# A change to a kernel

A Trainium2 kernel in Tile. Each change is traced through the code before it is run; then its result is given, and at the end why.

## The inputs

From the reference program:

~~~python
D_MODEL = 1024
BATCH = 1
SEQ = 512
DEPTH = 2
SSD_HEADS = 8
SSD_HEAD_DIM = 64
SSD_INNER = SSD_HEADS * SSD_HEAD_DIM
SSD_GROUPS = 2
SSD_STATE = 64
SSD_CONV = 5
SSD_CHUNK = 128
SSD_CONV_CH = SSD_INNER + 2 * SSD_GROUPS * SSD_STATE
S5_GROUP_CH = 16
S5_GROUPS = 24
S5_WIDTH = S5_GROUPS * S5_GROUP_CH
S5_STATE = 64
S5_MAX_RE = -1e-4
RET_HEADS = 8
RET_HEAD_DIM = 64
RET_WIDTH = RET_HEADS * RET_HEAD_DIM
RET_CHUNK = 128
ROPE_BASE = 10000.0
N_BRANCH = 3
D_FF = 2816
EPS = 1e-6
IN_PROJ_SIZES = (SSD_INNER, SSD_CONV_CH, 2 * SSD_HEADS, S5_WIDTH,
                 RET_WIDTH, RET_WIDTH, RET_WIDTH, RET_WIDTH, N_BRANCH * D_MODEL)
D_IN_PROJ = sum(IN_PROJ_SIZES)
kernel_name = 'hybrid_ssd_s5_retention_macaron_encoder'
~~~

The reference program's inputs, by name, type and shape:

~~~text
x: float32 [1, 512, 1024]
ffn1_norm: float32 [2, 1024]
ffn1_w_gate: float32 [2, 1024, 2816]
ffn1_w_up: float32 [2, 1024, 2816]
ffn1_w_down: float32 [2, 2816, 1024]
mix_norm: float32 [2, 1024]
w_in: float32 [2, 1024, 6800]
b_gate: float32 [2, 3072]
ssd_conv_w: float32 [2, 5, 768]
ssd_conv_b: float32 [2, 768]
ssd_dt_bias: float32 [2, 2, 8]
ssd_a_log: float32 [2, 2, 8]
ssd_d: float32 [2, 8]
ssd_norm: float32 [2, 512]
w_br_ssd: float32 [2, 512, 1024]
s5_lam_re: float32 [2, 2, 24, 64]
s5_lam_im: float32 [2, 2, 24, 64]
s5_log_step: float32 [2, 2, 24]
s5_b_re: float32 [2, 24, 64, 16]
s5_b_im: float32 [2, 24, 64, 16]
s5_c_re: float32 [2, 2, 24, 16, 64]
s5_c_im: float32 [2, 2, 24, 16, 64]
s5_d: float32 [2, 24, 16]
s5_glu_wv: float32 [2, 384, 384]
s5_glu_wg: float32 [2, 384, 384]
w_br_s5: float32 [2, 384, 1024]
ret_norm: float32 [2, 512]
w_br_ret: float32 [2, 512, 1024]
w_out: float32 [2, 1024, 1024]
ffn2_norm: float32 [2, 1024]
ffn2_w_gate: float32 [2, 1024, 2816]
ffn2_w_up: float32 [2, 1024, 2816]
ffn2_w_down: float32 [2, 2816, 1024]
final_norm: float32 [1024]
~~~

## The kernel

This version passes the check below. Parts that the changes do not touch are left out, as marked.

~~~python
import math
from contextlib import ExitStack
import numpy as np
import concourse.bass as bass
import concourse.tile as tile
from concourse import mybir
from concourse._compat import with_exitstack
F32 = mybir.dt.float32
F32R = mybir.dt.float32r
I32 = mybir.dt.int32
AF = mybir.ActivationFunctionType
ALU = mybir.AluOpType
AX = mybir.AxisListType
PSUM = bass.MemoryType.PSUM
P = 128
D = 1024
KD = D // P
S = 512
NT = S // P
FF = 2816
EPS = 1e-6
# ... lines 22 to 28 stand in the diff
NC = S // CH
C_ID, C_UI, C_LS, C_LI, C_US = 0, 128, 256, 384, 512
C_COS = 640
C_SIN = C_COS + 128
C_KD = C_SIN + 128
C_GAM = C_KD + 16
C_E16 = C_GAM + 8
C_N = C_E16 + 16
# ... lines 37 to 62 left out
M_MI, M_MO, M_MT, M_CF, M_RT, M_N = 0, 1024, 2048, 2560, 2816, 3328
V_N1, V_MX, V_N2, V_FN, V_BG, V_CB = 0, 16, 32, 48, 56, 104
W_CW, W_S5D = 0, 60
class Core:
    def __init__(self, ctx, tc, consts):
        self.tc, self.nc = tc, tc.nc
        nc = self.nc
        self.c1 = ctx.enter_context(tc.tile_pool(name="c1", bufs=1))
        self.wp = ctx.enter_context(tc.tile_pool(name="wp", bufs=3))
        self.tp = ctx.enter_context(tc.tile_pool(name="tp", bufs=2))
        self.ps = ctx.enter_context(tc.tile_pool(name="ps", bufs=4, space=PSUM))
        self.dr = ctx.enter_context(tc.tile_pool(name="dr", bufs=2, space=bass.MemoryType.DRAM))
# ... lines 75 to 87 left out
        self.hh = [None] * KD
        self.hl = [None] * KD
        self.x = [self.c1.tile([P, S], F32, name=f"x{k}") for k in range(KD)]
        self.nmh = self.c1.tile([P, 64], F32, name="nmh")
        nc.vector.memset(self.nmh, -0.5)
    def bank(self, tag="mm"):
        return self.ps.tile([P, 512], F32, tag=tag, name=f"ps_{tag}", bufs=3 if tag == "mm" else 5)
    def wload(self, src, nk, n):
        nc = self.nc
        st = self.wp.tile([P, 1024], F32, tag="wst", name="wst")
        sv = st[:, :nk * n]
        nc.sync.dma_start(sv.rearrange("p (k n) -> p k n", k=nk), src.rearrange("(k p) n -> p k n", p=P))
        hi = self.wp.tile([P, 1024], F32R, tag="whi", name="whi")
        lo = self.wp.tile([P, 1024], F32R, tag="wlo", name="wlo")
        nc.scalar.activation(hi[:, :nk * n], sv, AF.Copy)
        nc.vector.tensor_tensor(lo[:, :nk * n], sv, hi[:, :nk * n].bitcast(F32), ALU.subtract)
        return (hi[:, :nk * n].rearrange("p (k n) -> p k n", k=nk),
                lo[:, :nk * n].rearrange("p (k n) -> p k n", k=nk))
    def mm3(self, out, lh, ll, rh, rl, first, last):
        mm = self.nc.tensor.matmul
        mm(out, lh, rh, start=first, stop=False)
        mm(out, lh, rl, start=False, stop=False)
        mm(out, ll, rh, start=False, stop=last)
    def split(self, hi, lo, src, eng=None):
        self.nc.scalar.activation(hi, src, AF.Copy)
        (eng or self.nc.vector).tensor_tensor(lo, src, hi.bitcast(F32), ALU.subtract)
    def norm_k(self, k, gcol):
        nc = self.nc
        x = self.x[k]
        self.hh[k] = self.c1.tile([P, S], F32R, tag=f"hh{k}", name=f"hh{k}")
        self.hl[k] = self.c1.tile([P, S], F32R, tag=f"hl{k}", name=f"hl{k}")
# ... lines 119 to 128 left out
    def norm_fin(self):
# ... lines 130 to 133 left out
        pb = self.bank("sm")
# ... lines 135 to 147 left out
        self.rbc = self.c1.tile([P, S], F32, tag="rbc", name="rbc")
        nc.vector.tensor_copy(self.rbc, pr)
    def ffn(self, ap, wg, wu, wd, after, side=iter(())):
        nc = self.nc
        blocks = ((0, 10), (10, 22))
        for bi, (m0, m1) in enumerate(blocks):
# ... lines 154 to 177 left out
            nk = (m1 - m0) // 2
            for d in range(KD):
                pd = self.bank()
                for q in range(2):
                    r0 = (m0 + q * nk) * P
                    wh, wl = self.wload(wd[r0:r0 + nk * P, d * P:(d + 1) * P], nk, P)
# ... lines 184 to 191 left out
        with self.tc.high_priority(offset=-LAG):
            next(side, None)
    def load_x(self, x, ap):
# ... lines 195 to 200 left out
        for k in range(KD):
            pb = self.bank("sm")
# ... lines 203 to 205 left out
    def load_vecs(self, i):
# ... lines 207 to 224 left out
        for v, o, n in ((v1, self.vec, 116), (v2, self.vec2, 76)):
            pb = self.bank("sm")
# ... lines 227 to 230 left out
    def store_out(self, out, ap):
# ... lines 232 to 235 left out
        for t in range(NT):
            o = ap.tile([P, D], F32, tag="o", name="o", bufs=2)
            for h in range(2):
                pb = self.bank("sm")
# ... lines 240 to 243 left out
    def proj_td(self, w, c0, n):
# ... lines 245 to 247 left out
        nk = min(KD, 1024 // n)
        ws = [self.wload(w[kc * P:(kc + nk) * P, c0:c0 + n], nk, n) for kc in range(0, KD, nk)]
        for t in range(NT):
            tc_ = slice(t * P, (t + 1) * P)
            for k in range(KD):
                wh, wl = ws[k // nk]
# ... lines 254 to 256 left out
    def proj_dt(self, w, c0):
        pb = self.bank()
        wh, wl = self.wload(w[:, c0:c0 + P], KD, P)
        for k in range(KD):
            self.mm3(pb, wh[:, k], wl[:, k], self.hh[k], self.hl[k], k == 0, k == KD - 1)
        return pb
# ... lines 263 to 266 left out
    def bc(self, ap, shape):
        return ap.to_broadcast(shape)
    def retention(self, w, L, bh, bl, mid=lambda: None):
        nc = self.nc
        con = self.con
        with self.tc.tile_pool(name="ret", bufs=2) as rp:
            for hg in range(2):
# ... lines 274 to 286 left out
                for t in range(NT):
                    kr = self.rotary(rp, kv[t], t)
                    kd = rp.tile([P, 4, 2, 64], F32, tag="kd", name="kd", bufs=1)
                    dec = con[:, C_KD + 8 * hg:C_KD + 8 * hg + 8].rearrange("p (h d) -> p h d", d=2)
                    nc.vector.tensor_tensor(kd, self.bc(kr.rearrange("p (h e) -> p h e", h=4).unsqueeze(2), [P, 4, 2, 64]),
                                            self.bc(dec.unsqueeze(3), [P, 4, 2, 64]), ALU.mult)
                    pb = self.bank("sm")
# ... lines 294 to 302 left out
                st = rp.tile([P, NT, 256], F32, tag="st", name="st", bufs=1)
# ... lines 304 to 317 left out
                for t in range(NT):
                    tc_ = slice(t * P, (t + 1) * P)
# ... lines 320 to 328 left out
                    for h in range(4):
                        o = 64 * (h % 2)
                        nc.tensor.matmul(psc[h % 2][:, (h // 2) * P:(h // 2 + 1) * P], kT[o:o + 64, h // 2, tc_],
# ... lines 332 to 337 left out
                    py = self.bank("sm")
                    for h in range(4):
                        hs = slice(h * 64, (h + 1) * 64)
                        nc.tensor.matmul(py[:, hs], pm[:, h * P:(h + 1) * P], v[:, t, hs], start=True, stop=False)
                        nc.tensor.matmul(py[:, hs], qdT[:, h * P:(h + 1) * P], st[:, t, hs], start=False, stop=True)
                    y2 = rp.tile([P, 256], F32, tag="y2", name="y2")
                    nc.scalar.activation(y2, py[:, :256], AF.Square)
                    ss = rp.tile([P, 4], F32, tag="ss", name="ss")
                    nc.vector.tensor_reduce(ss, y2.rearrange("p (h e) -> p h e", h=4), AX.X, ALU.add)
                    nc.vector.tensor_scalar(ss, ss, 1.0 / 64, EPS, ALU.mult, ALU.add)
                    rs = rp.tile([P, 4], F32, tag="rs", name="rs")
                    nc.gpsimd.tensor_tensor(rs, ss, self.nmh[:, :4], ALU.pow)
                    y = rp.tile([P, 256], F32, tag="y", name="y")
                    nc.vector.tensor_tensor(y.rearrange("p (h e) -> p h e", h=4),
                                            py[:, :256].rearrange("p (h e) -> p h e", h=4),
                                            self.bc(rs.unsqueeze(2), [P, 4, 64]), ALU.mult)
                    nc.gpsimd.tensor_tensor(y, y, sg[:, t], ALU.mult)
                    self.to_branch(y, 2, bh[2 * hg:], bl[2 * hg:], t, 68 + 4 * L + 2 * hg)
    def rotary(self, rp, pv, t, twice=False):
        nc = self.nc
        raw = rp.tile([P, 4, 2, 32], F32, tag="raw", name="raw")
        nc.scalar.activation(raw.rearrange("p h a e -> p (h a e)"), pv, AF.Copy, scale=self.rtd[:, t:t + 1])
        m = rp.tile([P, 2, 4, 32], F32, tag="rotm", name="rotm")
        c = rp.tile([P, 2, 4, 32], F32, tag="rotc", name="rotc")
        cs = self.bc(self.con[:, C_COS + 32 * t:C_COS + 32 * t + 32].unsqueeze(1), [P, 4, 32])
        sn = self.bc(self.con[:, C_SIN + 32 * t:C_SIN + 32 * t + 32].unsqueeze(1), [P, 4, 32])
# ... lines 364 to 368 left out
        for a, op in ((0, ALU.subtract), (1, ALU.add)):
            nc.vector.tensor_tensor(o[:, :, :, a], self.bc(c[:, a].unsqueeze(2), [P, 4, w, 32]),
                                    self.bc(m[:, a].unsqueeze(2), [P, 4, w, 32]), op)
        return o.rearrange("p h w a e -> p (h w a e)")
    def to_branch(self, y, n, bh, bl, t, gcol):
        nc = self.nc
        pb = self.bank("sm")
        for j in range(n):
            nc.tensor.transpose(pb[:, j * P:(j + 1) * P], y[:, j * P:(j + 1) * P], self.id)
        for j in range(n):
            g = self.vec2[:, gcol + j:gcol + j + 1]
            src, hi = pb[:, j * P:(j + 1) * P], bh[j][:, t * P:(t + 1) * P]
            nc.scalar.activation(hi, src, AF.Copy, scale=g)
            nc.vector.scalar_tensor_tensor(bl[j][:, t * P:(t + 1) * P], src, g, hi.bitcast(F32), ALU.mult, ALU.subtract)
# ... lines 383 to 401 left out
    def softplus(self, pool, x, n, tag):
# ... lines 403 to 410 left out
        v.tensor_tensor(e, e, d, ALU.mult)
        v.tensor_tensor(d, e, e, ALU.mult)
        s = pool.tile([P, n], F32, tag=tag + "s", name="sp_s")
        v.tensor_scalar(s, d, 1.0 / 17.0, None, ALU.mult)
        for f in (15.0, 13.0, 11.0, 9.0, 7.0, 5.0, 3.0):
            v.scalar_tensor_tensor(s, s, 1.0 / f, d, ALU.add, ALU.mult)
        v.scalar_tensor_tensor(s, s, 1.0, e, ALU.add, ALU.mult)
# ... lines 418 to 424 stand in the diff
        ui, li = con[:, C_UI:C_UI + P], con[:, C_LI:C_LI + P]
        with self.tc.tile_pool(name="ssd", bufs=1) as sp:
            dtb = self.row_bc(sp, i["ssd_dt_bias"][L].rearrange("d h -> (d h)"), 16, "dtb")
            alb = self.row_bc(sp, i["ssd_a_log"][L].rearrange("d h -> (d h)"), 16, "alb")
            dsk = self.row_bc(sp, i["ssd_d"][L], 8, "dsk")
            wst = sp.tile([P, KD, 16], F32, name="dtw")
            nc.sync.dma_start(wst, w[:, DT0:DT0 + 16].rearrange("(k p) n -> p k n", p=P))
            wdt = sp.tile([P, KD, 32], F32R, name="dtw2")
            self.split(wdt[:, :, 0:16], wdt[:, :, 16:32], wst)
            pdt = self.bank("sm")
            for k in range(KD):
                nc.tensor.matmul(pdt[:32], wdt[:, k], self.hh[k], start=k == 0, stop=False)
                nc.tensor.matmul(pdt[:16], wdt[:, k, 0:16], self.hl[k], start=False, stop=k == KD - 1)
            dts = sp.tile([32, S], F32, tag="y", name="dts", bufs=3)
            nc.scalar.activation(dts, pdt[:32], AF.Copy)
            ptd = self.bank("sm")
# ... lines 441 to 451 left out
            nc.vector.scalar_tensor_tensor(da, dt.rearrange("p (t d) -> p t d", d=16), -1.0,
                                           self.bc(a.unsqueeze(1), [P, NT, 16]), ALU.mult, ALU.mult)
# ... lines 454 to 457 left out
            pd = self.bank("sm")
            daf = da.rearrange("p t d -> p (t d)")
            for j, m in enumerate((con[:, C_LS:C_LS + P], con[:, C_US:C_US + P], ui, li, self.ones)):
                nc.tensor.matmul(pd[:, 64 * j:64 * j + 64], m, daf, start=True, stop=True)
            dec = sp.tile([P, 5, NT, 2, 8], F32, name="dec")
            nc.scalar.activation(dec.rearrange("p j t d h -> p (j t d h)"), pd[:, :320], AF.Exp)
            dt4 = dt.rearrange("p (t d h) -> p t d h", d=2, h=8)
            wds = sp.tile([P, NT, 2, 8], F32, name="wds")
            tot = sp.tile([P, NT, 2, 4], F32, name="tot")
            for d in range(2):
# ... lines 468 to 480 stand in the diff
                acc = sp.tile([P, S], F32, tag="y", name="cacc", bufs=3)
                wc = [self.vec2[:, W_CW + 30 * L + 6 * j + c:W_CW + 30 * L + 6 * j + c + 1] for j in range(5)]
                nc.scalar.activation(acc, pad[:, 0:S], AF.Copy, scale=wc[0])
                for j in range(1, 5):
                    nc.vector.scalar_tensor_tensor(acc, pad[:, j:j + S], wc[j], acc, ALU.mult, ALU.add)
                o = bT if c == 4 else cT if c == 5 else acc
                nc.scalar.activation(o, acc, AF.Silu, bias=self.vec[:, V_CB + 6 * L + c:V_CB + 6 * L + c + 1])
                if c < 5:
                    pt = self.bank("sm")
                    for t in range(NT):
# ... lines 491 to 501 stand in the diff
                    for g in range(2):
                        nc.tensor.matmul(pst[64 * g:64 * g + 64, :256], btd[:, t, 64 * g:64 * g + 64],
# ... lines 504 to 514 stand in the diff
                for t in range(NT):
# ... lines 516 to 521 stand in the diff
                                     start=True, stop=True)
                gm = sp.tile([P, 2, 2, P], F32, tag="gm", name="gm")
                for g in range(2):
                    for d, m in ((0, ui), (1, li)):
# ... lines 526 to 580 stand in the diff
                yield from self.s5_params(i, L, keep, sp, sd)
            pet, pot, bb, ct, m8, cd = self.s5k
            with self.tc.tile_pool(name="s5q", bufs=1) as bp:
                for b in range(NB):
                    yield from self.s5_mats(L, b, bp, m8, pet, pot, bb, ct, cd, sd)
    def s5_params(self, i, L, keep, sp, sd):
        nc = self.nc
        v = nc.vector
        tt, ts_, stt = v.tensor_tensor, v.tensor_scalar, v.scalar_tensor_tensor
        n = GRP
# ... lines 591 to 593 left out
        for nm in ("s5_lam_re", "s5_lam_im"):
            raw = sp.tile([n, 2, 64], F32, tag="lraw", name="lraw", bufs=2)
            nc.scalar.dma_start(raw, i[nm][L].rearrange("d g p -> g d p"))
            pb = self.bank("sm")
            nc.tensor.transpose(pb[:, :n], raw.rearrange("g d p -> g (d p)"), self.id[:n, :n])
            o = new(nm)
            v.tensor_copy(o, pb[:, :n])
            lam.append(o)
# ... lines 602 to 635 left out
        hs = new("hs")
        nc.scalar.activation(u[:, 0], nr_, AF.Sin, bias=hp)
        nc.scalar.activation(u[:, 1], r, AF.Sin)
        nc.scalar.activation(hs, r, AF.Sin, scale=0.5)
        nr = new("nr")
        tt(nr, em, u[:, 0], ALU.mult)
        tt(hs, hs, hs, ALU.mult)
        stt(nr, hs, -2.0, nr, ALU.mult, ALU.add)
# ... lines 644 to 648 left out
        den, t1, t2 = new("den"), new("t1"), new("t2")
# ... lines 650 to 656 left out
        tt(t2, lbi, li, ALU.mult)
        tt(t1, t1, t2, ALU.add)
        tt(cf[:, 0], t1, den, ALU.mult)
        tt(t1, lbi, lr, ALU.mult)
        tt(t2, nr, li, ALU.mult)
        tt(t1, t1, t2, ALU.subtract)
# ... lines 663 to 673 left out
        def pair(t, *ix):
            return t[(slice(None), 0) + ix], t[(slice(None), 1) + ix]
        for a0, a1, b in ((1, 2, 1), (1, 3, 2), (1, 5, 4)):
            bb = pair(pw, slice(b, b + 1))
            m = a1 - a0
            cmul(pair(pw, slice(a0 + b, a1 + b)), pair(pw, slice(a0, a1)),
                 tuple(self.bc(q, [P, m, n]) for q in bb), [m, n], v, f"cm{m}")
# ... lines 681 to 685 left out
        gp = nc.gpsimd
        with self.tc.tile_pool(name="s5r", bufs=1) as rp:
            rt = rp.tile([P, 2, n, NC], F32, tag="rt", name="rt")
# ... lines 689 to 693 left out
            gp.memset(rt[:, 0, :, 0:1], 1.0)
            gp.memset(rt[:, 1, :, 0:1], 0.0)
            half = 1
            while half < NC:
                step_ = n if half < 32 else n // 2
                for q0 in range(0, n, step_):
                    q = slice(q0, q0 + step_)
                    bb = tuple(self.bc(e[:, q].unsqueeze(2), [P, step_, half]) for e in pair(base))
                    cmul(pair(rt, q, slice(half, 2 * half)), pair(rt, q, slice(0, half)), bb,
                         [step_, half], gp, "cmr", rp)
                    if half >= 4:
                        yield
                if 2 * half < NC:
                    nb = sp.tile([P, 2, n], F32, tag="ubr", name="ubr", bufs=2)
                    cmul(pair(nb), pair(base), pair(base), [n], gp, "cmur")
                    base = nb
                half *= 2
            for q0 in range(0, n, n // 4):
                q = slice(q0, q0 + n // 4)
                n2 = rp.tile([P, n // 4, NC], F32, tag="cmr", name="n2")
                n3 = rp.tile([P, n // 4, NC], F32, tag="cmrz", name="n3")
                gp.tensor_tensor(n2, rt[:, 0, q], rt[:, 0, q], ALU.mult)
                gp.tensor_tensor(n3, rt[:, 1, q], rt[:, 1, q], ALU.mult)
                gp.tensor_tensor(n2, n2, n3, ALU.add)
                v.tensor_scalar(n2, n2, -0.5, 1.5, ALU.mult, ALU.add)
                gp.tensor_tensor(rt[:, 0, q], rt[:, 0, q], n2, ALU.mult)
                gp.tensor_tensor(rt[:, 1, q], rt[:, 1, q], n2, ALU.mult)
                yield
            for b in range(NB):
                nc.sync.dma_start(sd[b, :, M_RT:M_RT + 512].rearrange("p (r g c) -> p r g c", r=2, g=GB),
# ... lines 724 to 734 left out
        with self.tc.tile_pool(name="s5c", bufs=1) as qp:
            bb = keep.tile([P, 2, n, 16], F32, tag="bb", name="bb")
            braw = qp.tile([P, 2, n, 16], F32, tag="braw", name="braw")
            for ri, nm in enumerate(("s5_b_re", "s5_b_im")):
                for d in range(2):
                    nc.scalar.dma_start(braw[64 * d:64 * d + 64, ri], i[nm][L].rearrange("g p i -> p g i"))
            cmul(pair(bb), pair(braw), tuple(self.bc(q.unsqueeze(2), [P, n, 16]) for q in pair(cf)), [n, 16], v, "cmb", qp)
            ct = keep.tile([P, 2, n * 16], F32, tag="ct", name="ct")
            for ri, nm in enumerate(("s5_c_re", "s5_c_im")):
                craw = qp.tile([P, 3, 2, 64], F32, tag="craw", name="craw")
                for d in range(2):
                    nc.scalar.dma_start(craw[:, :, d], i[nm][L, d].rearrange("(b g) o p -> (g o) b p", b=3))
                pb = self.bank("sm")
                for b in range(3):
                    nc.tensor.transpose(pb[:, b * P:(b + 1) * P], craw[:, b].rearrange("x d p -> x (d p)"), self.id)
                nc.scalar.activation(ct[:, ri], pb[:, :384], AF.Copy, scale=1.0 if ri == 0 else -1.0)
        cd = keep.tile([P, 2, GB * 80], F32, name="cd")
# ... lines 752 to 777 stand in the diff
                for g in range(GB):
                    p0 = 64 * (b % 2) + 16 * g
                    nc.sync.dma_start(yt[p0:p0 + 16, b // 2],
                                      yd[b, :, g * NC:(g + 1) * NC].rearrange("(t o) c -> o t c", o=16))
            yh = sp.tile([P, 3, S], F32R, name="yh")
            yl = sp.tile([P, 3, S], F32R, name="yl")
            for k in range(3):
                self.split(yh[:, k], yl[:, k], yt[:, k].rearrange("p s c -> p (s c)"))
            for m in range(3):
                pp = []
                for nm in ("s5_glu_wg", "s5_glu_wv"):
                    wh, wl = self.wload(i[nm][L][:, m * P:(m + 1) * P], 3, P)
                    pb = self.bank()
                    for k in range(3):
                        self.mm3(pb, wh[:, k], wl[:, k], yh[:, k], yl[:, k], k == 0, k == 2)
                    pp.append(pb)
                sg = sp.tile([P, S], F32, tag="sg", name="sg")
                nc.scalar.activation(sg, pp[0], AF.Tanh, scale=0.5)
                o = sp.tile([P, S], F32, tag="go", name="go")
                v.scalar_tensor_tensor(o.rearrange("p (c s) -> p s c", s=CH), sg.rearrange("p (s c) -> p s c", s=CH),
                                       1.0, pp[1].rearrange("p (s c) -> p s c", s=CH), ALU.add, ALU.mult)
                nc.scalar.activation(bh[m], o, AF.Copy, scale=0.5)
                v.scalar_tensor_tensor(bl[m], o, 0.5, bh[m].bitcast(F32), ALU.mult, ALU.subtract)
    def s5_mats(self, L, b, sp, m8, pet, pot, bb, ct, cd, sd):
        nc = self.nc
        v, gp = nc.vector, nc.gpsimd
        gs = slice(GB * b, GB * b + GB)
        def outer(dst, a, c, shape, sub, tag):
            t = sp.tile([P] + shape, F32, tag=tag, name="ot")
            gp.tensor_tensor(t, a[1], c[1], ALU.mult)
# ... lines 808 to 811 left out
        pr, pi = (self.bc(pet[:, ri, gs].unsqueeze(3), [P] + sh) for ri in range(2))
        br, bi = (self.bc(bb[:, ri, gs].unsqueeze(2), [P] + sh) for ri in range(2))
        outer(xe[:, 0], (pr, pi), (br, bi), sh, True, "ot")
        outer(xe[:, 1], (pr, pi), (bi, br), sh, False, "ot")
        cv = ct.rearrange("p r (g o) -> p r g o", o=16)
        for ri in range(2):
            gp.tensor_copy(cd[:, ri].rearrange("p (g x) -> p g x", x=80)[:, :, 0:16], cv[:, ri, gs])
        mat = sp.tile([P, M_RT], F32, tag="mat", name="mat")
        mi = mat[:, M_MI:M_MI + 1024].rearrange("p (r g d x) -> p r g d x", r=2, g=GB, d=2)
        mo = mat[:, M_MO:M_MO + 1024].rearrange("p (r g t o) -> p r g t o", r=2, g=GB, t=CH)
        mt = mat[:, M_MT:M_MT + 512].rearrange("p (g t o) -> p g t o", g=GB, t=CH)
        cf = mat[:, M_CF:M_CF + 256].rearrange("p (g c) -> p g c", g=GB)
        yield
        pm = [self.bank("sm"), self.bank("sm")]
        for ri in range(2):
            for g in range(GB):
                for d in range(2):
                    c0 = (ri * GB + g) * 64
                    ds_ = slice(64 * d, 64 * d + 64)
# ... lines 831 to 835 left out
        pk = self.bank("sm")
# ... lines 837 to 843 left out
        v.scalar_tensor_tensor(kt[:, 7], self.con[:64, C_E16:C_E16 + 16], self.s5d[:, NB * L + b:NB * L + b + 1],
                               kt[:, 7], ALU.mult, ALU.add)
        pw = self.bank("sm")
        for t in range(CH):
# ... lines 848 to 850 left out
        nc.scalar.activation(mt.rearrange("p g t o -> p t g o"), pw.rearrange("p (t g o) -> p t g o", t=CH, g=GB), AF.Copy)
        sh2 = [GB, CH, 16]
        pr, pi = (self.bc(pot[:, ri, gs].unsqueeze(3), [P] + sh2) for ri in range(2))
        cr, cn = (self.bc(cv[:, ri, gs].unsqueeze(2), [P] + sh2) for ri in range(2))
        outer(mo[:, 0], (pr, pi), (cr, cn), sh2, False, "ot")
        outer(mo[:, 1], (pr, pi), (cn, cr), sh2, True, "ot")
        gp.tensor_copy(cf, self.bc(m8[:, gs].unsqueeze(2), [P, GB, NC]))
        gp.memset(cf[:, :, 0:1], 0.0)
        nc.sync.dma_start(sd[b, :, :M_RT], mat)
    def s5_block(self, b, sp, uc, sd, yd):
# ... lines 861 to 867 stand in the diff
        mt = mat[:, M_MT:M_MT + 512].rearrange("p (g t) -> p g t", g=GB)
        cf = mat[:, M_CF:M_CF + 256]
        rt = mat[:, M_RT:M_RT + 512].rearrange("p (r g c) -> p r g c", r=2, g=GB)
        pS = self.bank("sm")
        for ri in range(2):
            for g in range(GB):
                c0 = (ri * GB + g) * NC
# ... lines 875 to 882 stand in the diff
            for ri in range(2):
                src = s4[ds_, ri] if d == 0 else s4[ds_, ri, :, ::-1]
                v.tensor_tensor(za[ds_, ri], src, rt[ds_, 0], ALU.mult)
                v.tensor_tensor(zb[ds_, ri], src, rt[ds_, 1], ALU.mult)
        gp.tensor_tensor(z[:, 0], za[:, 0], zb[:, 1], ALU.add)
        gp.tensor_tensor(z[:, 1], za[:, 1], zb[:, 0], ALU.subtract)
        it = sp.tile([P, 2, GB, NC], F32, tag="it", name="it")
# ... lines 890 to 897 stand in the diff
        h = sp.tile([P, 2, GB, NC], F32, tag="z", name="h", bufs=2)
        gp.memset(h[0:64, :, :, 0:1], 0.0)
        gp.memset(h[64:128, :, :, NC - 1:NC], 0.0)
        for ri, op in ((0, ALU.subtract), (1, ALU.add)):
            v.tensor_tensor(h[0:64, ri, :, 1:NC], za[0:64, ri, :, 0:NC - 1], zb[0:64, 1 - ri, :, 0:NC - 1], op)
            v.tensor_tensor(h[64:128, ri, :, 0:NC - 1], za[64:128, ri, :, NC - 2::-1], zb[64:128, 1 - ri, :, NC - 2::-1], op)
        py = self.bank("sm")
        for g in range(GB):
            o = py[:, g * NC:(g + 1) * NC]
            nc.tensor.matmul(o, mt[:, g], uc[:, GB * b + g], start=True, stop=False)
# ... lines 908 to 910 left out
        nc.scalar.activation(yg, py[:, :n], AF.Gelu_apprx_tanh)
        nc.sync.dma_start(yd[b], yg)
    def gates(self, i, L, mp):
        nc = self.nc
        for b in range(3):
            for m in range(KD):
                pg = self.proj_dt(i["w_in"][L], GATE0 + b * D + m * P)
                gt = mp.tile([P, S], F32, tag="gate", name="gate", bufs=NGATE)
                nc.vector.tensor_tensor(gt, pg, self.rbc, ALU.mult)
# ... lines 920 to 928 stand in the diff
            for k in range(nk):
                self.mm3(py, wh[:, k], wl[:, k], bh[k], bl[k], k == 0, k == nk - 1)
            if b == 0:
                nc.vector.scalar_tensor_tensor(mixed[m], gt, 1.0, py, ALU.add, ALU.mult)
            else:
                nc.vector.scalar_tensor_tensor(gt, gt, 1.0, py, ALU.add, ALU.mult)
                nc.gpsimd.tensor_tensor(mixed[m], mixed[m], gt, ALU.add)
            if last is not None:
# ... lines 937 to 974 stand in the diff
    c.load_vecs(i)
    with tc.tile_pool(name="xin", bufs=1) as ap:
        c.load_x(i["x"], ap)
    for k in range(KD):
        c.norm_k(k, V_N1)
    c.norm_fin()
    for L in range(2):
        sd = c.dr.tile([NB, P, M_N], F32, tag="sd", name="sd")
        with tc.tile_pool(name="ffa", bufs=1) as ap:
            side = c.s5_prep(i, L, sd)
# ... lines 985 to 989 left out
        c.mixer(i, L, lambda d: c.norm_k(d, V_N2 + 8 * L), sd)
        c.norm_fin()
        with tc.tile_pool(name="ffb", bufs=1) as ap:
# ... lines 993 to 995 left out
    with tc.tile_pool(name="op", bufs=1) as ap:
        c.store_out(out, ap)
_INS = ['x', 'ffn1_norm', 'ffn1_w_gate', 'ffn1_w_up', 'ffn1_w_down', 'mix_norm', 'w_in', 'b_gate',
        'ssd_conv_w', 'ssd_conv_b', 'ssd_dt_bias', 'ssd_a_log', 'ssd_d', 'ssd_norm', 'w_br_ssd',
        's5_lam_re', 's5_lam_im', 's5_log_step', 's5_b_re', 's5_b_im', 's5_c_re', 's5_c_im', 's5_d',
        's5_glu_wv', 's5_glu_wg', 'w_br_s5', 'ret_norm', 'w_br_ret', 'w_out',
        'ffn2_norm', 'ffn2_w_gate', 'ffn2_w_up', 'ffn2_w_down', 'final_norm']
def kernel(**inputs):
    import concourse.bacc as bacc
    from concourse.bass_utils import run_bass_kernel_spmd
    nc = bacc.Bacc("TRN2", target_bir_lowering=False, num_devices=1)
    arrays, aps = {}, {}
    for name in _INS:
        a = np.ascontiguousarray(inputs[name])
        arrays[f"in_{name}"] = a
        aps[name] = nc.dram_tensor(f"in_{name}", a.shape, mybir.dt.from_np(a.dtype), kind="ExternalInput").ap()
# ... lines 1012 to 1018 stand in the diff
~~~

## The check

Each version is built for the chip and then run in the instruction-level simulator with its race detector on. The run must end, and the outputs must be finite and agree with the reference within bounds. A version can fail by a data race, a semaphore race, a deadlock, NaN or inf, wrong values, a read of memory that it has not written, or a refusal by the build. The simulator fills memory that was never written with NaN and refuses most reads of bytes that still belong to an earlier tile. Tile gives a tile its slot at its first write; tiles of one tag take their slots in the order in which the code first writes them, while other ready work may be reordered; a deadlock over slots is found when the kernel is built. The race detector takes semaphore waits and drains, with what follows from them, as order. Queue order serves between TensorE's matmuls and transposes, except in the row-tile case below; on another engine it does not order a compute instruction's write after an earlier compute instruction's read, whatever the distance. It also counts as data races, when nothing orders them, two engines on one PSUM bank and 32-partition quadrant, reads included; two matmuls from different row tiles of one tiling mode into one bank and quadrant; and two Pool instructions in which different Q7 cores both read or both write the same 16 partitions, the cores being counted from each operand's start partition. A wait on an engine's compute instruction covers its earlier compute instructions. Most reads of SBUF or PSUM bytes last written under another tensor's name are refused, padding included.

## Change 1, to the kernel above

~~~diff
--- before.py
+++ after.py
@@ -22,7 +22,7 @@
 Z0, XBC0, DT0, U0, Q0, K0, V0, G0, GATE0 = 0, 512, 1280, 1296, 1680, 2192, 2704, 3216, 3728
 GRP = 24
 GB = 4
-NGATE = 10
+NGATE = 5
 LAG = 400
 NB = GRP // GB
 CH = 8
@@ -418,7 +418,7 @@
         v.tensor_scalar(d, x, 0.0, None, ALU.max)
         v.scalar_tensor_tensor(s, s, 2.0, d, ALU.mult, ALU.add)
         return s
-    def ssd(self, i, L, bh, bl):
+    def ssd(self, i, L, xs, hook=lambda: None):
         nc = self.nc
         con = self.con
         w = i["w_in"][L]
@@ -468,13 +468,12 @@
                 nc.vector.tensor_tensor(wds[:, :, d], dt4[:, :, d], dec[:, d, :, d], ALU.mult)
                 for g in range(2):
                     nc.vector.tensor_copy(tot[64 * g:64 * g + 64, :, d], dec[64 * g:64 * g + 64, 4, :, d, 4 * g:4 * g + 4])
-            xs = sp.tile([P, NT, 512], F32, name="xs")
             bT = sp.tile([P, S], F32, name="bT")
             cT = sp.tile([P, S], F32, name="cT")
             btd = sp.tile([P, NT, P], F32, name="btd")
             for c in (4, 0, 1, 2, 3, 5):
                 pb = self.proj_dt(w, XBC0 + c * P)
-                pad = sp.tile([P, S + 4], F32, tag="pad", name="pad")
+                pad = sp.tile([P, S + 4], F32, tag="rb", name="pad", bufs=2)
                 nc.gpsimd.memset(pad[:, 0:2], 0.0)
                 nc.gpsimd.memset(pad[:, S + 2:S + 4], 0.0)
                 nc.vector.tensor_tensor(pad[:, 2:S + 2], pb, self.rbc, ALU.mult)
@@ -491,11 +490,14 @@
                         nc.tensor.transpose(pt[:, t * P:(t + 1) * P], o[:, t * P:(t + 1) * P], self.id)
                     dst = btd if c == 4 else xs[:, :, c * P:(c + 1) * P]
                     nc.vector.tensor_copy(dst, pt.rearrange("p (t c) -> p t c", t=NT))
-            st = sp.tile([P, NT, 2, 4, 64], F32, name="sst")
+            hook()
+            st = sp.tile([P, 6, 256], F32, name="sst")
+            def stv(t, d):
+                return st[:, 2 * t + d - 1].rearrange("p (h e) -> p h e", h=4)
             for d, order in ((0, (0, 1, 2, 3)), (1, (3, 2, 1, 0))):
                 for ci in range(3):
                     t, tn = order[ci], order[ci + 1]
-                    xw = sp.tile([P, 8, 64], F32, tag="xw", name="xw", bufs=2)
+                    xw = sp.tile([P, 8, 64], F32, tag="bm", name="xw", bufs=2)
                     nc.gpsimd.tensor_tensor(xw, xs[:, t].rearrange("p (h e) -> p h e", h=8),
                                             self.bc(wds[:, t, d].unsqueeze(2), [P, 8, 64]), ALU.mult)
                     pst = self.bank("sm")
@@ -504,11 +506,12 @@
                                          xw[:, 4 * g:4 * g + 4].rearrange("p h e -> p (h e)"), start=True, stop=True)
                     pv = pst[:, :256].rearrange("p (h e) -> p h e", h=4)
                     if ci == 0:
-                        nc.vector.tensor_copy(st[:, tn, d], pv)
+                        nc.vector.tensor_copy(stv(tn, d), pv)
                     else:
-                        nc.vector.tensor_tensor(st[:, tn, d], st[:, t, d],
+                        nc.vector.tensor_tensor(stv(tn, d), stv(t, d),
                                                 self.bc(tot[:, t, d].unsqueeze(2), [P, 4, 64]), ALU.mult)
-                        nc.vector.tensor_tensor(st[:, tn, d], st[:, tn, d], pv, ALU.add)
+                        nc.vector.tensor_tensor(stv(tn, d), stv(tn, d), pv, ALU.add)
+            hook()
             sz = sp.tile([P, NT, 512], F32, name="sz")
             for j in range(2):
                 zv = self.proj_td(w, Z0 + 256 * j, 256)
@@ -516,6 +519,26 @@
                     nc.scalar.activation(sz[:, t, 256 * j:256 * j + 256], zv[t], AF.Silu, scale=self.rtd[:, t:t + 1])
             for t in range(NT):
                 tc_ = slice(t * P, (t + 1) * P)
+                hook()
+                w_ = sp.tile([P, 512], F32, tag="y", name="w_", bufs=3)
+                w3 = w_.rearrange("p (h e) -> p h e", h=8)
+                nc.gpsimd.tensor_tensor(w3, xs[:, t].rearrange("p (h e) -> p h e", h=8),
+                                        self.bc(dsk.unsqueeze(2), [P, 8, 64]), ALU.mult)
+                d0, d1 = (1 if t == 0 else 0), (1 if t == NT - 1 else 2)
+                po = [self.bank("sm"), self.bank("sm")]
+                for g in range(2):
+                    gs = slice(64 * g, 64 * g + 64)
+                    nc.tensor.matmul(po[g][:, d0 * 256:d1 * 256], cT[gs, tc_],
+                                     st[gs, 2 * t + d0 - 1:2 * t + d1 - 1].rearrange("p d x -> p (d x)"),
+                                     start=True, stop=True)
+                t2 = sp.tile([P, 2, 8, 64], F32, tag="t2", name="t2")
+                for d in range(d0, d1):
+                    for g in range(2):
+                        nc.vector.tensor_tensor(t2[:, d, 4 * g:4 * g + 4],
+                                                po[g][:, d * 256:(d + 1) * 256].rearrange("p (h e) -> p h e", h=4),
+                                                self.bc(dec[:, 2 + d, t, d, 4 * g:4 * g + 4].unsqueeze(2), [P, 4, 64]),
+                                                ALU.mult)
+                    nc.gpsimd.tensor_tensor(w3, w3, t2[:, d], ALU.add)
                 pgs = [self.bank("sm"), self.bank("sm")]
                 for g in range(2):
                     nc.tensor.matmul(pgs[g][:, :P], bT[64 * g:64 * g + 64, tc_], cT[64 * g:64 * g + 64, tc_],
@@ -526,55 +549,38 @@
                         nc.vector.tensor_tensor(gm[:, d, g], pgs[g][:, :P], m, ALU.mult)
                 py = self.bank("sm")
                 for g in range(2):
-                    tds = []
+                    hs = slice(4 * g, 4 * g + 4)
+                    bm = sp.tile([P, 4, P], F32, tag="bm", name="bm", bufs=2)
+                    nc.gpsimd.tensor_tensor(bm, self.bc(gm[:, 0, g].unsqueeze(1), [P, 4, P]),
+                                            self.bc(dt4[:, t, 0, hs].unsqueeze(2), [P, 4, P]), ALU.mult)
+                    for h in range(4):
+                        nc.vector.scalar_tensor_tensor(bm[:, h], gm[:, 1, g], dt4[:, t, 1, 4 * g + h:4 * g + h + 1],
+                                                       bm[:, h], ALU.mult, ALU.add)
+                    seg = self.bank("sm")
                     for d, m, lm in ((0, ui, self.ls_r), (1, li, self.us_r)):
-                        seg = self.bank("sm")
                         rb = sp.tile([P, 2, 4, P], F32R, tag="rb", name="rb", bufs=2)
                         for j, s_ in enumerate((dah.bitcast(F32), dal)):
                             (nc.vector if j == 0 else nc.gpsimd).tensor_tensor(
                                 rb[:, j], self.bc(m.unsqueeze(1), [P, 4, P]),
                                 self.bc(s_[:, t, 8 * d + 4 * g:8 * d + 4 * g + 4].unsqueeze(2), [P, 4, P]), ALU.mult)
                         for j in range(2):
-                            nc.tensor.matmul(seg, lm, rb[:, j].rearrange("p h t -> p (h t)"), start=j == 0, stop=j == 1)
-                        e = sp.tile([P, 4, P], F32, tag="e", name="e", bufs=3)
-                        nc.scalar.activation(e.rearrange("p h t -> p (h t)"), seg, AF.Exp)
-                        for h in range(4):
-                            nc.vector.scalar_tensor_tensor(e[:, h], e[:, h], dt4[:, t, d, 4 * g + h:4 * g + h + 1],
-                                                           gm[:, d, g], ALU.mult, ALU.mult)
-                        tds.append(e)
-                    nc.vector.tensor_tensor(tds[0], tds[0], tds[1], ALU.add)
+                            nc.tensor.matmul(seg, lm, rb[:, j].rearrange("p h t -> p (h t)"),
+                                             start=d + j == 0, stop=d + j == 2)
+                    e = sp.tile([P, 4, P], F32, tag="e", name="e", bufs=3)
+                    nc.scalar.activation(e.rearrange("p h t -> p (h t)"), seg, AF.Exp)
+                    nc.vector.tensor_tensor(e, e, bm, ALU.mult)
                     for h in range(4):
-                        hs = slice((4 * g + h) * 64, (4 * g + h + 1) * 64)
-                        nc.tensor.matmul(py[:, hs], tds[0][:, h], xs[:, t, hs], start=True, stop=True)
-                y = sp.tile([P, 512], F32, tag="y", name="y", bufs=3)
-                y3 = y.rearrange("p (h e) -> p h e", h=8)
-                nc.gpsimd.tensor_tensor(y3, xs[:, t].rearrange("p (h e) -> p h e", h=8),
-                                        self.bc(dsk.unsqueeze(2), [P, 8, 64]), ALU.mult)
-                nc.vector.tensor_tensor(y, y, py, ALU.add)
-                d0, d1 = (1 if t == 0 else 0), (1 if t == NT - 1 else 2)
-                po = [self.bank("sm"), self.bank("sm")]
-                for g in range(2):
-                    nc.tensor.matmul(po[g][:, d0 * 256:d1 * 256], cT[64 * g:64 * g + 64, tc_],
-                                     st[64 * g:64 * g + 64, t, d0:d1].rearrange("p d h e -> p (d h e)"),
-                                     start=True, stop=True)
-                t2 = sp.tile([P, 2, 8, 64], F32, tag="t2", name="t2")
-                for d in range(d0, d1):
-                    for g in range(2):
-                        nc.vector.tensor_tensor(t2[:, d, 4 * g:4 * g + 4],
-                                                po[g][:, d * 256:(d + 1) * 256].rearrange("p (h e) -> p h e", h=4),
-                                                self.bc(dec[:, 2 + d, t, d, 4 * g:4 * g + 4].unsqueeze(2), [P, 4, 64]),
-                                                ALU.mult)
-                    nc.gpsimd.tensor_tensor(y3, y3, t2[:, d], ALU.add)
-                nc.gpsimd.tensor_tensor(y, y, sz[:, t], ALU.mult)
+                        hc = slice((4 * g + h) * 64, (4 * g + h + 1) * 64)
+                        nc.tensor.matmul(py[:, hc], e[:, h], xs[:, t, hc], start=True, stop=True)
+                nc.vector.tensor_tensor(w_, w_, py, ALU.add)
+                nc.vector.tensor_tensor(w_, w_, sz[:, t], ALU.mult)
                 y2 = sp.tile([P, 512], F32, tag="y", name="y2", bufs=3)
-                nc.scalar.activation(y2, y, AF.Square)
                 ss = sp.tile([P, 1], F32, tag="ss", name="ss", bufs=2)
-                nc.vector.tensor_reduce(ss, y2, AX.X, ALU.add)
+                nc.scalar.activation(y2, w_, AF.Square, accum_out=ss)
                 nc.vector.tensor_scalar(ss, ss, 1.0 / 512, EPS, ALU.mult, ALU.add)
                 rs = sp.tile([P, 1], F32, tag="rs", name="rs", bufs=2)
                 nc.gpsimd.tensor_tensor(rs, ss, self.nmh[:, :1], ALU.pow)
-                nc.vector.tensor_scalar(y, y, rs, None, ALU.mult)
-                self.to_branch(y, 4, bh, bl, t, 60 + 4 * L)
+                nc.vector.tensor_scalar(xs[:, t], w_, rs, None, ALU.mult)
     def s5_prep(self, i, L, sd):
         with self.tc.tile_pool(name="s5k", bufs=1) as keep:
             with self.tc.tile_pool(name="s5p", bufs=1) as sp:
@@ -752,26 +758,24 @@
         gp.memset(cd, 0.0)
         self.s5k = (pet, pot, bb, ct, m8, cd)
         yield
-    def s5(self, i, L, bh, bl, sd, mid=lambda: None):
-        nc = self.nc
-        v, gp = nc.vector, nc.gpsimd
+    def s5_in(self, i, L, sp):
+        nc = self.nc
         w = i["w_in"][L]
         ud = self.dr.tile([3 * P, CH * NC], F32, tag="ud", name="ud")
-        yd = self.dr.tile([NB, P, GB * NC], F32, tag="yd", name="yd")
-        with self.tc.tile_pool(name="s5", bufs=1) as sp:
-            uc = sp.tile([P, GRP, NC], F32, name="uc")
-            for k in range(3):
-                pb = self.proj_dt(w, U0 + k * P)
-                uu = sp.tile([P, CH, NC], F32, tag="uu", name="uu")
-                v.tensor_tensor(uu, pb.rearrange("p (c s) -> p s c", s=CH),
-                                self.rbc.rearrange("p (c s) -> p s c", s=CH), ALU.mult)
-                nc.sync.dma_start(ud[k * P:(k + 1) * P], uu.rearrange("p s c -> p (s c)"))
-            for s_ in range(CH):
-                nc.sync.dma_start(uc[16 * s_:16 * s_ + 16],
-                                  ud[:, s_ * NC:(s_ + 1) * NC].rearrange("(g i) c -> i g c", i=16))
-            for b in range(NB):
-                self.s5_block(b, sp, uc, sd, yd)
-        mid()
+        for k in range(3):
+            pb = self.proj_dt(w, U0 + k * P)
+            uu = sp.tile([P, CH, NC], F32, tag="za", name="uu")
+            nc.vector.tensor_tensor(uu, pb.rearrange("p (c s) -> p s c", s=CH),
+                                    self.rbc.rearrange("p (c s) -> p s c", s=CH), ALU.mult)
+            nc.sync.dma_start(ud[k * P:(k + 1) * P], uu.rearrange("p s c -> p (s c)"))
+        uc = sp.tile([P, GRP, NC], F32, name="uc")
+        for s_ in range(CH):
+            nc.sync.dma_start(uc[16 * s_:16 * s_ + 16],
+                              ud[:, s_ * NC:(s_ + 1) * NC].rearrange("(g i) c -> i g c", i=16))
+        return uc
+    def s5_glu(self, i, L, bh, bl, yd):
+        nc = self.nc
+        v = nc.vector
         with self.tc.tile_pool(name="glu", bufs=1) as sp:
             yt = sp.tile([P, 3, CH, NC], F32, name="yt")
             for b in range(NB):
@@ -861,7 +865,7 @@
         nc = self.nc
         v, gp = nc.vector, nc.gpsimd
         n = GB * NC
-        mat = sp.tile([P, M_N], F32, tag="mat", name="mat", bufs=2)
+        mat = sp.tile([P, M_N], F32, tag="mat", name="mat")
         nc.sync.dma_start(mat, sd[b])
         mi = mat[:, M_MI:M_MI + 1024].rearrange("p (r g d) -> p r g d", r=2, g=GB)
         mo = mat[:, M_MO:M_MO + 1024].rearrange("p (r g t) -> p r g t", r=2, g=GB)
@@ -875,8 +879,8 @@
                 nc.tensor.matmul(pS[:, c0:c0 + NC], mi[:, ri, g], uc[:, GB * b + g],
                                  start=True, stop=True)
         s4 = pS.rearrange("p (r g c) -> p r g c", r=2, g=GB)
-        za = sp.tile([P, 2, GB, NC], F32, tag="za", name="za", bufs=2)
-        zb = sp.tile([P, 2, GB, NC], F32, tag="zb", name="zb", bufs=2)
+        za = sp.tile([P, 2, GB, NC], F32, tag="za", name="za")
+        zb = sp.tile([P, 2, GB, NC], F32, tag="zb", name="zb")
         z = sp.tile([P, 2, GB, NC], F32, tag="z", name="z", bufs=2)
         for d in range(2):
             ds_ = slice(64 * d, 64 * d + 64)
@@ -890,8 +894,8 @@
         for ri in range(2):
             v.tensor_tensor_scan(it[:, ri].rearrange("p g c -> p (g c)"), cf,
                                  z[:, ri].rearrange("p g c -> p (g c)"), 0.0, ALU.mult, ALU.add)
-        za = sp.tile([P, 2, GB, NC], F32, tag="za", name="ia", bufs=2)
-        zb = sp.tile([P, 2, GB, NC], F32, tag="zb", name="ib", bufs=2)
+        za = sp.tile([P, 2, GB, NC], F32, tag="za", name="ia")
+        zb = sp.tile([P, 2, GB, NC], F32, tag="zb", name="ib")
         for ri in range(2):
             gp.tensor_tensor(za[:, ri], it[:, ri], rt[:, 0], ALU.mult)
             gp.tensor_tensor(zb[:, ri], it[:, ri], rt[:, 1], ALU.mult)
@@ -920,9 +924,10 @@
                 c = 24 * L + 8 * b + m
                 nc.scalar.activation(gt, gt, AF.Tanh, bias=self.hbg[:, c:c + 1], scale=0.5)
                 yield gt
-    def combine(self, b, nk, wbr, gts, bh, bl, mixed, last=None):
+    def combine(self, b, nk, wbr, gts, bh, bl, mixed, fill, last=None):
         nc = self.nc
         for m in range(KD):
+            fill(b * KD + m + 1)
             gt = gts[b * KD + m]
             wh, wl = self.wload(wbr[:, m * P:(m + 1) * P], nk, P)
             py = self.bank()
@@ -937,38 +942,54 @@
                 last(m)
     def mixer(self, i, L, after, sd):
         nc = self.nc
-        with self.tc.tile_pool(name="mxb", bufs=1) as mp:
-            def br(n):
-                return ([mp.tile([P, S], F32R, tag=f"bh{k}", name="bh") for k in range(n)],
-                        [mp.tile([P, S], F32R, tag=f"bl{k}", name="bl") for k in range(n)])
+        pool = self.tc.tile_pool
+        with pool(name="mxb", bufs=1) as mp:
             gen = self.gates(i, L, mp)
             gts = []
             def fill(n):
                 while len(gts) < min(n, 3 * KD):
                     gts.append(next(gen))
-            bh, bl = br(4)
-            self.ssd(i, L, bh, bl)
-            fill(NGATE)
-            with self.tc.tile_pool(name="mix", bufs=1) as xp:
-                mixed = [xp.tile([P, S], F32, name=f"mixed{m}") for m in range(KD)]
-                self.combine(0, 4, i["w_br_ssd"][L], gts, bh, bl, mixed)
-                bh, bl = br(3)
-                self.s5(i, L, bh, bl, sd, lambda: fill(NGATE + KD))
-                self.combine(1, 3, i["w_br_s5"][L], gts, bh, bl, mixed)
-                bh, bl = br(4)
-                self.retention(i["w_in"][L], L, bh, bl, lambda: fill(3 * KD))
-                with self.tc.tile_pool(name="mxo", bufs=1) as op:
-                    mh = [op.tile([P, S], F32R, name=f"mh{m}") for m in range(KD)]
-                    ml = [op.tile([P, S], F32R, name=f"ml{m}") for m in range(KD)]
-                    self.combine(2, 4, i["w_br_ret"][L], gts, bh, bl, mixed,
-                                 lambda m: self.split(mh[m], ml[m], mixed[m]))
-                    for d in range(KD):
-                        pb = self.bank()
-                        wh, wl = self.wload(i["w_out"][L][:, d * P:(d + 1) * P], KD, P)
-                        for k in range(KD):
-                            self.mm3(pb, wh[:, k], wl[:, k], mh[k], ml[k], k == 0, k == KD - 1)
-                        nc.vector.scalar_tensor_tensor(self.x[d], pb, 0.5, self.x[d], ALU.mult, ALU.add)
-                        after(d)
+            def br(p, n, nm):
+                return ([p.tile([P, S], F32R, tag=f"{nm}h{k}", name="bh") for k in range(n)],
+                        [p.tile([P, S], F32R, tag=f"{nm}l{k}", name="bl") for k in range(n)])
+            with pool(name="xsp", bufs=1) as xsp:
+                xs = xsp.tile([P, NT, 512], F32, name="xs")
+                yd = self.dr.tile([NB, P, GB * NC], F32, tag="yd", name="yd")
+                with pool(name="s5", bufs=1) as s5p:
+                    uc = self.s5_in(i, L, s5p)
+                    blocks = iter(range(NB))
+                    def hook():
+                        b = next(blocks, None)
+                        if b is not None:
+                            self.s5_block(b, s5p, uc, sd, yd)
+                    self.ssd(i, L, xs, hook)
+                    fill(NGATE)
+                with pool(name="mix", bufs=1) as xp:
+                    mixed = [xp.tile([P, S], F32, name=f"mixed{m}") for m in range(KD)]
+                    with pool(name="bra", bufs=1) as bp:
+                        bh, bl = br(bp, 4, "a")
+                        for t in range(NT):
+                            self.to_branch(xs[:, t], 4, bh, bl, t, 60 + 4 * L)
+                        self.combine(0, 4, i["w_br_ssd"][L], gts, bh, bl, mixed, fill)
+                        bh, bl = br(bp, 3, "a")
+                        self.s5_glu(i, L, bh, bl, yd)
+                        self.combine(1, 3, i["w_br_s5"][L], gts, bh, bl, mixed, fill)
+                    with pool(name="brc", bufs=1) as bp:
+                        bh, bl = br(bp, 4, "c")
+                        self.retention(i["w_in"][L], L, bh, bl)
+                        fill(2 * KD + NGATE)
+                        with pool(name="mxo", bufs=1) as op:
+                            mh = [op.tile([P, S], F32R, name=f"mh{m}") for m in range(KD)]
+                            ml = [op.tile([P, S], F32R, name=f"ml{m}") for m in range(KD)]
+                            self.combine(2, 4, i["w_br_ret"][L], gts, bh, bl, mixed, fill,
+                                         lambda m: self.split(mh[m], ml[m], mixed[m]))
+                            for d in range(KD):
+                                pb = self.bank()
+                                wh, wl = self.wload(i["w_out"][L][:, d * P:(d + 1) * P], KD, P)
+                                for k in range(KD):
+                                    self.mm3(pb, wh[:, k], wl[:, k], mh[k], ml[k], k == 0, k == KD - 1)
+                                nc.vector.scalar_tensor_tensor(self.x[d], pb, 0.5, self.x[d], ALU.mult, ALU.add)
+                                after(d)
 @with_exitstack
 def hybrid_encoder_kernel(ctx: ExitStack, tc: tile.TileContext, i, out):
     c = Core(ctx, tc, i["consts"])
@@ -1012,7 +1033,7 @@
     arrays["in_consts"] = const_table()
     aps["consts"] = nc.dram_tensor("in_consts", (P, C_ALL), F32, kind="ExternalInput").ap()
     out = nc.dram_tensor("out", (1, S, D), F32, kind="ExternalOutput").ap()
-    with tile.TileContext(nc) as tc:
+    with tile.TileContext(nc, schedule_with_timeline_sim=True) as tc:
         hybrid_encoder_kernel(tc, aps, out)
     r = run_bass_kernel_spmd(nc, [arrays], core_ids=[0])
     return r.results[0]["out"]
~~~

### Trace

**Step 1. Hunks in order.**
- `NGATE = 5`: tag `gate` falls from 10 slots to 5.
- `ssd` takes `xs` and `hook`, and drops `bh`, `bl`.
- `xs` leaves pool `ssd`; `pad` joins tag `rb` (2 slots).
- `sst` becomes `[P, 6, 256]`, addressed by `stv`; `xw` moves to tag `bm`; two `hook()` calls are added.
- In the `t` loop, `hook()`, `w_`, `po` and `t2` come first; `bm` is new; one `seg` bank takes both directions; `accum_out=ss`; the result goes to `xs[:, t]`.
- `s5` splits into `s5_in` and `s5_glu`; `uu` joins tag `za`.
- `mat`, `za`, `zb` fall to one slot.
- `combine` calls `fill`; `mixer` re-nests its pools.
- `TileContext` gets `schedule_with_timeline_sim=True`.

**Step 2. Can the gates deadlock with five slots?** `fill(NGATE)` after `ssd` writes gates 0 to 4. `combine(0)` at m=0 calls `fill(1)`, a no-op, and reads gate 0. At m=5, `fill(6)` writes gate 5 into gate 0's slot, whose last read was `mixed[0]` at m=0. At m=7 gate 7 takes gate 2's slot. `combine(1)` m=0 fills gate 8, whose slot was gate 3's. After retention, `fill(2 * KD + NGATE)` asks for 21, so gates 16 to 20 replace 11 to 15, all consumed by the end of `combine(1)`. At m=5 of `combine(2)`, `fill(22)` writes gate 21 over 16. Every old gate's last reader precedes its successor in the code, and m=7 reaches 24, so `gts[23]` exists.

**Step 3. Do late gates read stale `hh`?** `proj_dt` reads `self.hh`, `self.hl` and `self.rbc`. `after(d)` rewrites `hh` only in the `w_out` loop, after `combine(2)` has drawn gate 23. The order in the code is right, and Tile tracks it.

**Step 4. Are the `sst` indices consistent?** `stv(t, d)` is row 2t+d-1. Writes for d=0 have tn=1,2,3, giving rows 1,3,5; for d=1 tn=2,1,0 gives rows 4,2,0. All six rows are written, on both 64-partition halves. Reads: t=0 has d0=1, d1=2, so slice 0:1; t=1 gives 1:3, rows (1,0) and (1,1); t=3 gives 5:6. The output columns `d0 * 256:d1 * 256` have matching widths 256, 512, 256. At t=0 only `t2[:, 1]` is written and only that is read. No unwritten byte is read.

**Step 5. Is one `seg` for two directions correct?** The flags are d=0,j=0 start; (0,1) and (1,0) neither; (1,1) stop. That is one group of four over all 512 columns of one bank, with only one `first_mm`, so no bits are cleared midway. By their names `ls_r` is strict lower and `ui` inclusive upper: the d=0 sum runs over s<k<=t and is exactly zero for s>=t. With `us_r` and `li` it runs over t<=k<s and is zero for s<=t. So on each side exp(sum) is the active direction's factor, and on the diagonal it is 1. `gm[:, 0]` and `gm[:, 1]` carry the masks, and `bm` holds gm0·dt0 + gm1·dt1. The old result was e0·dt0·gm0 + e1·dt1·gm1, which is the same value. The table's own lines are left out; the names and old use support this reading.

**Step 6. Slots of `sm` (5).** First writes per t, in order: `pS`, `py` of `s5_block`, po0, po1, pgs0, pgs1, seg(g0), ssd `py`, seg(g1). `py` of `ssd` is first written after seg(g0), despite its earlier `bank` call. The tile five places before seg(g1) is po1, read out into `t2` earlier in the code. The ssd `py` is freed by the add into `w_`, before the next hook's needs. No cycle arises. `po[0]` and `po[1]` come from row tiles 0 and 64 but are separate banks, so the row-tile conflict does not occur; `pgs` is alike.

**Step 7. Shared tags.** In `rb`, `pad` has 516 words, all written by two memsets and the `rbc` multiply before the reads `pad[:, j:j + S]`; the last read reaches column 515. `rb` writes both j halves before its matmuls. In `bm`, `xw` and `bm` are both 512 words and fully written. In `y`, `w_` and `y2` take two of three slots per t, and `cacc` is finished by then. In `za`, `uu` is 8·64=512 words, as is `za`; `za` is last read making `z`, before `ia` is written; `ia` is last read making `h`. `mat` with one slot is read by the last matmul of block b before block b+1 loads. All are sequential in code order, so one slot costs only time.

**Step 8. Hook count.** One after the conv loop, one after the states, four in the t loop: 6, and NB = 24/4 = 6. Every `yd[b]` is written before `s5_glu` reads it. `uc` is filled by DMA before `ssd` is called. `sd` is now read earlier; the lines that drain `s5_prep` are left out, but `mixer` follows them in the code.

**Step 9. Writing into `xs[:, t]`.** Its last readers are the `xw` products (all t, earlier), the `w_` product and the `py` matmuls of the same t. All precede the write in code, and Tile adds the waits. `to_branch(xs[:, t], 4, ...)` reads it later from pool `xsp`, which is still open.

**Step 10. Operand rules.** GpSimd touches no PSUM: `bm`, `w3` and `t2` are SBUF tiles starting at partition 0, so each Q7 core keeps its partitions. `t2` and `w_ + py` have one PSUM input each. `accum_out=ss` is fp32 `[P, 1]`; the Trainium skill describes a ScalarE accumulator that sums along the free dimension, and `ss` crosses to VectorE by a tracked dependency.

**Step 11. Space.** Large `ssd` tiles: before 63,312 B plus `mxb` 36,864, giving 100,176. After: `ssd` 51,200, `xsp` 8,192, `s5` about 30,720 (`yg` taken as 1,024), gates 10,240, giving 100,352. Growth is about 176 B plus padding; the other phases shrink or match. The absolute total cannot be formed, since pool `tp` and several constants are left out.

**Step 12. Second `br(bp, 3, "a")`.** It reuses `ah0` to `ah2` with one slot; they are first written in `s5_glu`, after `combine(0)` last reads the old ones. Pools close in nested order.

**Step 13. Weighing.** No fault was followed to a failure. Residual risks are the unseen space total and the altered scheduler argument. The riskiest new access is the in-place `xs[:, t]` write, closed by the `py[:, hc]` matmuls and the `w_` chain on which it depends. The forecast is a pass.

Verdict before the run: it passes the check (chance of passing: 79 in 100).

### Result

The version passed the check.

## Why change 1 passed

A near version deadlocked:

~~~text
DeadlockException: Deadlock detected!
Tile gate_7815 (needed by I-7816, InstTensorTensor from kernel.py::923) is waiting for a slot of tag 'gate' (without tag= or offset=, a tile's tag is its name) of pool 'mxb' (bufs=5); all of that tag's slots are held by gate_7645, gate_7679, gate_7713, gate_7747, gate_7781.
Tile ps_mm_7911 (needed by I-7912, InstMatmult from kernel.py::108) is waiting for a slot of tag 'mm' of pool 'ps' (bufs=3); all of that tag's slots are held by ps_mm_7784, ps_mm_7818, ps_mm_7852.
[cut]
~~~

From that version to this one:

~~~diff
--- before.py
+++ after.py
@@ -978,5 +978,5 @@
                         bh, bl = br(bp, 4, "c")
                         self.retention(i["w_in"][L], L, bh, bl)
-                        fill(3 * KD)
+                        fill(2 * KD + NGATE)
                         with pool(name="mxo", bufs=1) as op:
                             mh = [op.tile([P, S], F32R, name=f"mh{m}") for m in range(KD)]
~~~

It holds because a gate is never first written ahead of the read that frees its slot. Tag `gate` has five slots. After retention `fill(2 * KD + NGATE)` asks for 21 gates, so gates 16 to 20 take the slots of 11 to 15, all read by `combine(1)`. Gate 21 waits until `fill(b * KD + m + 1)` at m=5 of `combine(2)`, after gate 16 was read at m=0.

The near version's `fill(3 * KD)` asks for 24 there, before any `combine(2)` read. Its message shows five gates holding all slots and `gate_7815` waiting; by the even spacing of 34, those are likely gates 16 to 20, then 21. The three held `mm` banks `ps_mm_7784`, `ps_mm_7818` and `ps_mm_7852` are likely the `pg` tiles of gates 21 to 23, whose reader `nc.vector.tensor_tensor(gt, pg, self.rbc, ALU.mult)` needs a gate slot. `ps_mm_7911` is likely the first `py` of `combine(2)`, which needs one of those banks; that product must be read together with gate 16 before the gate slot frees. So the cycle closes over two tags.

The rule, from the check's text and the message: tiles of one tag are first written in code order, and a slot frees only after its tile's last use.

On a chip. No chip run of this version is shown, and a pass in the simulator leaves that open.

The trace in hindsight. The forecast was right. Step 2 decided it: it traced the five slots through all three `combine` calls and rested on `fill(2 * KD + NGATE)`. It did not follow the `mm` banks.

Step 11 is false: "before 63,312 B" should be 63,504 unpadded, so "giving 100,176" should be 100,368, and `yg` takes two slots of 1,024 B, so "giving 100,352" should be 101,376 and "Growth is about 176 B" should be 1,008 B.

Step 3 is false where it says that `proj_dt` reads `self.rbc`: the printed `proj_dt` reads only `self.hh` and `self.hl`, and `gates` reads `self.rbc` in `nc.vector.tensor_tensor(gt, pg, self.rbc, ALU.mult)`. Its conclusion stands, since `norm_fin`, which rewrites `self.rbc`, is called after `mixer`.

Step 5 rested on the names of the left-out mask table, step 8 on the left-out drain of `s5_prep`, step 11 on an assumed `yg` size. The pass settles for the simulator the doubts over space and the scheduler argument.

To carry over. When a tag's slot count is cut while tiles are produced ahead of use, count at every fill how many are unread, and check that the consumer's own bank cannot be held by producers waiting for a slot.
